# A change to a kernel

A Trainium2 kernel in raw Bass. Each change is traced through the code before it is run; then its result is given, and at the end why.

## The inputs

From the reference program:

~~~python
D_MODEL = 1024
BATCH = 1
SEQ = 256
DEPTH = 1
ATT_HEADS = 8
HEAD_DIM = 64
ATT_WIDTH = ATT_HEADS * HEAD_DIM
CONV_GROUPS = 8
CONV_WIDTH = D_MODEL - ATT_WIDTH
CONV_K = 3
FFN_CONV_K = 3
D_FF = 2816
Q_BLOCK = 128
RMS_EPS = 1e-6
IN_COLS = 3 * ATT_WIDTH + 3 * CONV_WIDTH + 2 * D_MODEL
IN_SPLITS = (ATT_WIDTH, 2 * ATT_WIDTH, 3 * ATT_WIDTH,
             3 * ATT_WIDTH + CONV_WIDTH, 3 * ATT_WIDTH + 2 * CONV_WIDTH,
             3 * ATT_WIDTH + 3 * CONV_WIDTH, 3 * ATT_WIDTH + 3 * CONV_WIDTH + D_MODEL)
GDN_HEADS = 8
GDN_DK = 128
GDN_DV = 128
GDN_CONV = 4
GDN_CHUNK = 64
FOX_HEADS = 8
FOX_DH = 128
FOX_BLOCK = 128
D_FF_2 = 4 * D_MODEL
EPS = 1e-6
GDN_QK_W = GDN_HEADS * GDN_DK
GDN_V_W = GDN_HEADS * GDN_DV
FOX_W = FOX_HEADS * FOX_DH
IN_SPLITS_2 = (GDN_QK_W, GDN_QK_W, GDN_V_W, GDN_V_W, GDN_HEADS, GDN_HEADS,
             FOX_W, FOX_W, FOX_W, FOX_HEADS, D_MODEL, D_MODEL)
N_IN = sum(IN_SPLITS_2)
_drawn_inputs = setup_inputs
def setup_inputs(seed=0):
    out = dict(first_inputs(seed))
    for name, value in second_inputs(seed + 1).items():
        if name != "x":
            out[name + "_2"] = value
    return out
def setup_inputs(seed=0):
    import zlib
    import numpy as np
    out = dict(_drawn_inputs(seed))
    spreads = {}
    factors = {'norm_mix_g_2': 7.848,
     'gdn_norm_g_2': 8.0,
     'fox_q_norm_g_2': 21.394,
     'fox_k_norm_g_2': 8.0,
     'norm_mlp_g_2': 16.811}
    for name, (base, spread) in spreads.items():
        noise = np.random.default_rng([zlib.crc32(name.encode()), seed]).standard_normal(out[name].shape)
        drawn = base * np.exp(spread * noise) if base else spread * noise
        out[name] = __import__('jax').numpy.asarray(drawn.astype(out[name].dtype))
    for name, factor in factors.items():
        out[name] = (out[name] * factor).astype(out[name].dtype)
    return out
~~~

## The kernel

This version passes the check below. Parts that the changes do not touch are left out, as marked.

~~~python
from contextlib import ExitStack
import concourse.bass as bass
from concourse import mybir
F32 = mybir.dt.float32
F32R = mybir.dt.float32r
ALU = mybir.AluOpType
ACT = mybir.ActivationFunctionType
AX = mybir.AxisListType.X
P = 128
T = 256
D = 1024
DC = D // P
NH = 8
DFF1 = 2816
FC1 = DFF1 // P
# ... lines 16 to 19 left out
NRAW = 3
NW = 3
AHEAD = 2
# ... lines 23 to 31 stand in the diff
EXP_LN = "natural_log_exp_and_others"
class Steps:
    def __init__(self, sem, *names):
        self.sem, self.names = sem, names
    def __call__(self, name, n=0):
        return self.sem, n * len(self.names) + self.names.index(name) + 1
class Side:
    def __init__(self):
        self.now = []
    def add(self, work):
        self.now.append(work)
    def tick(self):
        for work in list(self.now):
            if next(work, self) is self:
                self.now.remove(work)
# ... lines 47 to 67 left out
def pause(n):
    for _ in range(n):
        yield
def two_blocks(nc, x, norm_mix_pre, w_in, conv_mix_w, w_att_branch, w_conv_branch, w_out, norm_mix_post,
# ... lines 72 to 75 left out
    with ctx:
        base = 16640
        off = {"p": 0}
        def at(name, shape, o, dt=F32):
# ... lines 80 to 89 left out
        def steps(name, *names):
            return Steps(sem(name), *names)
        RAW = [fixed(f"raw{i}", [P, 2048]) for i in range(NRAW)]
        WH = [fixed(f"wh{i}", [P, 2048], F32R) for i in range(NW)]
        WL = [fixed(f"wl{i}", [P, 2048], F32R) for i in range(NW)]
# ... lines 95 to 97 left out
        ss = fixed("ss", [P, 4])
        rs = fixed("rs", [P, 4])
        factor = fixed("factor", [P, 2])
        XH = fixed("xh", [P, 8, T], F32R)
        XL = fixed("xl", [P, 8, T], F32R)
        XRES = fixed("xres", [P, 2, D])
        XS = fixed("xs", [P, 2, D])
        FG = fixed("fg", [P, 2, D])
# ... lines 106 to 120 left out
        CG = {"mix": 0, "ffn": 8, "mix2": 16, "mlp2": 24, "cmix": 32, "gn": 44, "fq": 45, "fk": 46,
# ... lines 122 to 145 left out
        m1H = reg("m1H", [P, 8, T], 0, F32R, place=STAYS)
        m1L = reg("m1L", [P, 8, T], 8, F32R, place=STAYS)
# ... lines 148 to 152 left out
        GN = reg("gn", [P, D], 52, place=STAYS)
# ... lines 154 to 196 left out
        sgb = [reg(f"sgb{i}", [P, 2, T], 76 + 2 * i, place=MOVES) for i in range(2)]
        f2H = reg("f2H", [P, FC2, T], 0, F32R, place=STAYS)
        f2L = reg("f2L", [P, FC2, T], 32, F32R, place=STAYS)
# ... lines 200 to 206 stand in the diff
            return PS[3 + 2 * a + h][:].rearrange("p (c t) -> p c t", c=4)
        def flat(ap):
            return ap.rearrange("p c t -> p (c t)")
# ... lines 210 to 223 left out
        ld_r, ld_rows, ld_hb, ld_gp, ld_gn, ld_gsw, stored = (
            sem(n) for n in ("ld_r", "ld_rows", "ld_hb", "ld_gp", "ld_gn", "ld_gsw", "stored"))
        N_ROWS = 14
        raw = [sem(f"raw_in{i}") for i in range(NRAW)]
        raw_rest = sem("raw_in_rest")
        hi = steps("w_hi", "half")
        lo = steps("w_lo", "half")
        lop = steps("w_lo_pool", "half")
        mm = steps("mm_end", "part")
# ... lines 233 to 236 left out
        nrs = steps("norm_rstd", "var", "pow")
        nsc = steps("norm_scaled", "lo", "up")
        ntr = steps("norm_turned", "turn")
        xth = steps("x_hi", "hi")
        xtl = steps("x_lo", "lo")
# ... lines 242 to 247 stand in the diff
        prs = steps("post_rstd", "var", "pow")
        px = steps("post_x", "x")
# ... lines 250 to 253 left out
        cva = steps("conv_act", "cc", "y0", "y1", "hi")
# ... lines 255 to 262 left out
        ymd = steps("y_att_dve", "m", "s", "lo")
        ymh = steps("y_att_hi", "hi")
# ... lines 265 to 267 left out
        fpr = steps("up_product", "pr")
# ... lines 269 to 341 left out
        units = []
        frees = []
        def unit_of(src, r0, kc, c0, mode, free=None, k0=0, first=True):
# ... lines 345 to 406 left out
        NU = len(units)
# ... lines 408 to 410 left out
        def halves_of(u):
            kc = units[u][1]
            return (0, (kc + 1) // 2), ((kc + 1) // 2, kc)
        lo_at = {}
        n_lo = [0, 0]
        for u in range(NU):
            for h in range(2):
# ... lines 418 to 443 stand in the diff
            xv = x[0].rearrange("(a p) n -> p a n", p=P)
            chunks = "a (c p) -> (a c) p"
            def weights(u):
                src, s = units[u][0], u % NRAW
                if u >= NRAW:
                    e.wait_ge(*lo_at[u - NRAW, 0])
                    e.wait_ge(*lo_at[u - NRAW, 1])
                e.dma_start(tile_of(RAW, u), src).then_inc(raw[s], 16)
            for a in range(2):
                e.dma_start(XRES[:, a, :], xv[:, a, :]).then_inc(ld_x[a], 16)
            for k, signal in ((0, raw[0]), (4, raw_rest)):
                e.dma_start(tile_of(RAW, 0)[:, k:k + 4, :], units[0][0][:, k:k + 4, :]).then_inc(signal, 16)
# ... lines 456 to 469 left out
                            ).then_inc(ld_rows, 16)
            e.dma_start(R4[0:96, :], gdn_conv_w_2[0].rearrange(chunks, p=P)).then_inc(ld_rows, 16)
# ... lines 472 to 485 stand in the diff
                for a in range(2):
                    e.wait_ge(*fin("x", 2 * i + a))
                    e.dma_start(ov[:, a, 512 * i:512 * i + 512], XRES[:, a, 512 * i:512 * i + 512]).then_inc(stored, 16)
            e.wait_ge(stored, 64)
        def gpsimd(e):
            soon, side = Side(), Side()
# ... lines 492 to 545 left out
            def rstd(pows, a, total, summed):
                e.wait_ge(*summed)
                in_turn()
                signals(e.tensor_scalar(rs[:, a:a + 1], total, 1.0 / D, 1e-6, ALU.mult, ALU.add), pows)
                in_turn()
                signals(e.tensor_tensor(rs[:, 2 + a:3 + a], rs[:, a:a + 1], npow[:, 0:1], ALU.pow), pows)
            def low(u):
                k, kc = halves_of(u)[1]
                H, L, R = (tile_of(t, u)[:, k:kc, :] for t in (WH, WL, RAW))
                e.wait_ge(*hi("half", 2 * u + 1))
                in_turn()
                signals(e.tensor_tensor(L, R, H.bitcast(F32), ALU.subtract), lop)
# ... lines 558 to 560 left out
            def unit(u, at=None, begins=None):
                if u + AHEAD in POOL_HALF:
                    soon.add(later(lambda: low(u + AHEAD), 4))
                for t in range(1, ticks(u) + 1):
                    if t == at:
                        begins()
                    soon.tick()
                    side.tick()
            def part():
                for _ in range(4):
                    soon.tick()
                    side.tick()
# ... lines 573 to 589 left out
            def up_product(i):
                yield from pause(4)
                s = i % 2
                e.wait_ge(*fge("ge", i))
                in_turn()
                signals(e.tensor_tensor(ya[s][:], ya[s][:], yg[s][:], ALU.mult), fpr)
# ... lines 596 to 634 left out
            def o_norm(a):
# ... lines 636 to 638 left out
                signals(e.tensor_tensor(G_fac[:, a, :], G_os[:, a, :], npow[:, 0:8], ALU.pow), onP)
            constants()
            for a in range(2):
                rstd(nrs, a, ss[:, a:a + 1], nsq("sq", a))
            low(0)
            side.add(late_constants())
            for u in range(U_CV):
# ... lines 646 to 660 stand in the diff
                unit(u)
            for a in range(2):
                rstd(prs, a, ss[:, 2 + a:3 + a], pred("sum", 2 + a))
                e.wait_ge(*px("x", 2 + a))
                rstd(nrs, a, ss[:, a:a + 1], nsq("sq", 4 + a))
# ... lines 666 to 691 left out
        def vector(e):
            soon, side = Side(), Side()
            def low(u, h):
                k, kc = halves_of(u)[h]
                H, L, R = (tile_of(t, u)[:, k:kc, :] for t in (WH, WL, RAW))
                e.wait_ge(*hi("half", 2 * u + h))
                e.tensor_tensor(L, R, H.bitcast(F32), ALU.subtract).then_inc(lo.sem)
# ... lines 699 to 705 stand in the diff
            def unit(u, at=None, begins=None):
                if u == 0:
                    soon.add(later(lambda: (low(1, 0), low(1, 1)), 1))
                if u + AHEAD < NU:
                    soon.add(lows(u + AHEAD))
                for t in range(1, ticks(u) + 1):
                    if t == at:
                        begins()
                    soon.tick()
                    side.tick()
            def part(u=None):
                if u is not None:
                    soon.add(lows(u))
                for _ in range(4):
                    soon.tick()
                    side.tick()
            def copy(o, i):
                return e.tensor_copy(o, i)
            def mac(o, i, s, acc):
                return e.scalar_tensor_tensor(o, i, s, acc, ALU.mult, ALU.add)
            def end_of(u, part=1):
                e.wait_ge(*ended(u, part))
            def scaled(n, a):
                e.wait_ge(*nrs("pow", 2 * n + a))
                for k in (0, 512):
                    e.tensor_scalar(XS[:, a, k:k + 512], XRES[:, a, k:k + 512], rs[:, 2 + a:3 + a], None, ALU.mult
                                    ).then_inc(nsc.sem)
            def x_low(n, gcol, c):
                b = 3 + c // 2
                e.wait_ge(*xth("hi", 8 * turn_of(n) + (c | 1)))
                e.scalar_tensor_tensor(XL[:, c, :], PS[b][:, (c % 2) * 256:(c % 2 + 1) * 256], COLS[:, gcol + c:gcol + c + 1],
                                       XH[:, c, :].bitcast(F32), ALU.mult, ALU.subtract).then_inc(xtl.sem)
# ... lines 738 to 744 stand in the diff
                    e.tensor_reduce(ss[:, 2 + a:3 + a], gv_[:, 11, a, 0:2], AX, ALU.add).then_inc(pred.sem)
# ... lines 746 to 763 stand in the diff
                e.wait_ge(*gn("rest"))
                copy(COLS[:, 8:275], PS[7][:, 8:275]).then_inc(cols.sem)
# ... lines 766 to 779 left out
            def conv_mix(i):
# ... lines 781 to 784 left out
                for j in range(2):
                    e.wait_ge(*cva(f"y{j}", i))
                    mac(cvy[:, j, 1:T], pp[:, j, 0:T - 1], wc(j, 1), cvy[:, j, 1:T]).then_inc(cvd.sem)
                    e.wait_ge(*cvd(f"y1{j}", i))
                    mac(cvy[:, j, 2:T], pp[:, j, 0:T - 2], wc(j, 0), cvy[:, j, 2:T]).then_inc(cvd.sem)
            def conv_mix_low(i):
                yield from pause(2)
                e.wait_ge(*cva("hi", i))
                sl = slice(2 * i, 2 * i + 2)
                e.tensor_tensor(ycL[:, sl, :], cvy[:], ycH[:, sl, :].bitcast(F32), ALU.subtract).then_inc(cvd.sem)
            def y_att_low(i):
                sl = slice(2 * i, 2 * i + 2)
                e.wait_ge(*ymh("hi", i))
                e.tensor_tensor(m1L[:, sl, :], mt[i % 2][:], m1H[:, sl, :].bitcast(F32), ALU.subtract).then_inc(ymd.sem)
# ... lines 799 to 805 stand in the diff
                    for d in (1, 2):
# ... lines 807 to 813 stand in the diff
                e.wait_ge(*fhi("hi", i))
                e.tensor_tensor(fL[:, sl, :], ya[i % 2][:], fH[:, sl, :].bitcast(F32), ALU.subtract).then_inc(flo.sem)
            def small_weights_low():
                yield from pause(19)
                e.wait_ge(*gwh("hi"))
                e.tensor_tensor(gswL[:], gsw[:], gswH[:].bitcast(F32), ALU.subtract).then_inc(gwl.sem)
            def small():
# ... lines 821 to 823 left out
                copy(gst[:], ps[0:24, 0:256]).then_inc(sdv.sem)
                yield from pause(6)
                e.wait_ge(*spe("turn"))
                copy(gsm[:], ps[:, 256:304].rearrange("p (a n) -> p a n", a=2)).then_inc(sdv.sem)
# ... lines 828 to 853 left out
                copy(CX[:, 1, :], PS[4][0:NH, 256:512]).then_inc(sdv.sem)
# ... lines 855 to 857 left out
                copy(gv_[:, 2:5].rearrange("p n a h -> p (n a h)"), PS[5][:, 0:48]).then_inc(sdv.sem)
# ... lines 859 to 1035 left out
            def y_gdn_low(i):
                sl = slice(2 * i, 2 * i + 2)
                e.wait_ge(*ygh("hi", i))
# ... lines 1039 to 1045 left out
            copy(COLS[:, 0:8], PS[7][:, 0:8]).then_inc(cols.sem)
# ... lines 1047 to 1058 left out
            for i in range(2):
# ... lines 1060 to 1063 left out
                e.tensor_tensor(flat(pp[:]), main_ps(U_CV + 3 * i + 1), flat(ccs[:]), ALU.mult).then_inc(cvd.sem)
# ... lines 1065 to 1068 left out
                e.tensor_tensor(flat(cvy[:]), main_ps(U_CV + 3 * i + 2), flat(cvy[:]), ALU.mult).then_inc(cvd.sem)
# ... lines 1070 to 1079 left out
            for i in range(4):
# ... lines 1081 to 1085 left out
                if i >= 2:
                    e.wait_ge(*ymd("lo", i - 2))
                e.tensor_tensor(flat(m[:]), main_ps(U_YA + i), flat(sga[:, sl, :]), ALU.mult).then_inc(ymd.sem)
                e.wait_ge(*ymd("m", i))
                e.tensor_tensor(m[:], m[:], mcv[:, sl, :], ALU.add).then_inc(ymd.sem)
                if i < 3:
# ... lines 1092 to 1113 stand in the diff
                unit(v)
            u = U_DN + 5
            unit(u, 5, lambda: post(1, u, 0, 0))
            post(1, u, 0, 1)
            for v in range(U_DN + 6, AHEAD2[0]):
                unit(v)
            part(U_FQ - 1)
# ... lines 1121 to 1137 stand in the diff
            side.add(small())
            part(U_FQ + 4)
            side.add(fox_norm(1))
            part()
# ... lines 1142 to 1174 left out
            for i in range(4):
# ... lines 1176 to 1180 left out
                e.tensor_tensor(flat(v), main_ps(U_YG + i), flat(v), ALU.mult).then_inc(ygd.sem)
# ... lines 1182 to 1187 left out
            def out2(i, a):
                v = XRES[:, a, 512 * i:512 * i + 512]
                end_of(U_WO2 + 2 * i + 1, a)
                e.tensor_tensor(v, v, main_ps(U_WO2 + 2 * i + 1, a), ALU.add).then_inc(w2d.sem)
# ... lines 1192 to 1194 left out
            def last_factor(a):
                f = factor[:, a:a + 1]
                e.wait_ge(*nsq("sq", 6 + a))
                e.tensor_scalar(f, ss[:, a:a + 1], 1.0 / D, 1e-6, ALU.mult, ALU.add).then_inc(f3.sem)
# ... lines 1199 to 1201 left out
                e.tensor_tensor(f, f, rs[:, a:a + 1], ALU.mult).then_inc(f3.sem)
# ... lines 1203 to 1214 left out
            def final(i, a):
# ... lines 1216 to 1218 left out
                mac(v, main_ps(U_DN2 + 8 * i + 7, a), factor[:, a:a + 1], v).then_inc(fin.sem)
# ... lines 1220 to 1224 left out
        def scalar(e):
            soon, side = Side(), Side()
            def high(u, h):
                k, kc = halves_of(u)[h]
# ... lines 1229 to 1236 stand in the diff
            def second_high(u):
                yield
                high(u, 1)
            def unit(u, at=None, begins=None):
                if u == 0:
                    high(1, 0)
                    high(1, 1)
                if u + AHEAD < NU:
                    high(u + AHEAD, 0)
                    soon.add(second_high(u + AHEAD))
                for t in range(1, ticks(u) + 1):
                    if t == at:
                        begins()
                    soon.tick()
                    side.tick()
            def part(u=None):
                if u is not None:
                    high(u, 0)
                    soon.add(second_high(u))
                for _ in range(4):
                    soon.tick()
                    side.tick()
            def end_of(u, part=1):
                e.wait_ge(*ended(u, part))
            def copy(o, i, scale=1.0):
                return e.activation(o, i, ACT.Copy, scale=scale)
# ... lines 1263 to 1267 left out
            def squares(a, spare=XS):
                e.activation(spare[:, a, :], XRES[:, a, :], ACT.Square, accum_out=ss[:, a:a + 1]).then_inc(nsq.sem)
            def x_high(n, gcol, g):
                e.wait_ge(*ntr("turn", 4 * turn_of(n) + g))
# ... lines 1272 to 1274 left out
            def norm(n, gcol):
                for g in range(4):
                    x_high(n, gcol, g)
            def post(p, u, i, a):
                end_of(u, a)
                if p == 1:
# ... lines 1281 to 1288 stand in the diff
                z, O, o = PS[3 + 2 * s], PS[7], 64 * s
                me = att_act[s]
                for i in range(4):
                    yield
                    e.wait_ge(*att_pe[s]("z", i))
                    copy(zs[:], z[:, 0:384]).then_inc(me.sem)
# ... lines 1295 to 1305 left out
                    copy(oH[o:o + 64, i, :], O[o:o + 64, 0:256]).then_inc(me.sem)
                    yield from pause(2)
            def conv_mix_high(i):
                e.wait_ge(*cvd("cb", i))
                copy(ycH[:, 2 * i:2 * i + 2, :], cvy[:]).then_inc(cva.sem)
            def y_att_high(i):
                e.wait_ge(*ymd("s", i))
                copy(m1H[:, 2 * i:2 * i + 2, :], mt[i % 2][:]).then_inc(ymh.sem)
            def up_gelu(i):
# ... lines 1315 to 1319 left out
                copy(fH[:, 2 * i:2 * i + 2, :], ya[i % 2][:]).then_inc(fhi.sem)
            def small_weights_high():
                yield from pause(19)
                e.wait_ge(ld_gsw, 32)
                copy(gswH[:], gsw[:]).then_inc(gwh.sem)
# ... lines 1325 to 1493 left out
            def gate(u, dst, done, f=ACT.Sigmoid):
                end_of(u)
                e.activation(dst, main_ps(u).rearrange("p (c t) -> p c t", c=2), f).then_inc(done.sem)
# ... lines 1497 to 1513 left out
            def keep_half(u, a, dst, kept):
                end_of(u, a)
                copy(dst, main_ps(u, a)).then_inc(kept.sem)
# ... lines 1517 to 1521 left out
            for i in range(2):
# ... lines 1523 to 1526 left out
                copy(flat(ccs[:]), main_ps(U_CV + 3 * i)).then_inc(cva.sem)
# ... lines 1528 to 1530 left out
                if i:
                    e.wait_ge(*cvd("lo", i - 1))
# ... lines 1533 to 1548 left out
            for i in range(4):
                unit(U_YA + i)
                if i < 3:
# ... lines 1552 to 1572 stand in the diff
                    e.activation(dst[:, j, :], main_ps(U_UP + v)[:, j * 256:(j + 1) * 256], ACT.Identity,
# ... lines 1574 to 1579 stand in the diff
                side.add(fox_norm(n))
            for v in range(U_DN, U_DN + 5):
                unit(v)
            u = U_DN + 5
            unit(u, 5, lambda: post(1, u, 0, 0))
            post(1, u, 0, 1)
            for v in range(U_DN + 6, AHEAD2[0]):
                unit(v)
            part(U_FQ - 1)
            part(U_FQ)
            part()
            post(1, U_FQ - 1, 1, 0)
            e.wait_ge(*px("x", 2))
# ... lines 1593 to 1609 stand in the diff
            part()
            side.add(small())
            part(U_FQ + 4)
            keep_fqk(1)
            part()
# ... lines 1615 to 1690 left out
        def tensor(e):
            side = Side()
            def turn(o, i):
                return e.transpose(o, i, ident[:])
            def mul(o, l, r, start=True, stop=True):
                return e.matmul(o, l, r, start=start, stop=stop, skip_group_check=True)
            def unit(u, xh, xl, x_hi=None, x_lo=None, fresh=False, by_parts=False, from_norm=False, at=None, begins=None):
                _, kc, mode, bank, k0, first, done = units[u]
                half = (kc + 1) // 2
                H, L = tile_of(WH, u), tile_of(WL, u)
                every = 3 * 512 // COLUMNS[mode]
# ... lines 1702 to 1704 left out
                order = [(c, q, j) for c in range(2) for q, j in (late if fresh and c == 0 else passes)]
                if from_norm:
                    known = [q for q in range(kc) if by_parts and q < half]
                    order = [(c, q, j) for c in range(2) for q, j in passes if q in known]
# ... lines 1709 to 1715 left out
                ends = [max(n for n, (c, _, _) in enumerate(order) if c == part) for part in range(2)]
                begun = set()
                for n, (c, q, j) in enumerate(order):
# ... lines 1719 to 1721 left out
                    if opens and use >= MAIN and (c == 0 or mode == "A"):
                        e.wait_ge(*frees[use - MAIN])
                    if c == 0:
                        if q in (0, half) and j == 0:
                            e.wait_ge(*hi("half", 2 * u + (q > 0)))
                        if q in (0, half) and j == 2:
                            e.wait_ge(*lo_at[u, int(q > 0)])
# ... lines 1729 to 1738 left out
                    if n == ends[c]:
                        k.then_inc(mm.sem)
# ... lines 1741 to 1745 left out
            def part(u, a, xh, xl, x_hi, x_lo, at=None, begins=None):
                _, kc, _, bank, k0, first, done = units[u]
                half = kc // 2
                H, L = tile_of(WH, u), tile_of(WL, u)
                order = [(q, 0) for q in range(kc)] + [(q, 2) for q in range(half)]
                order += [(q, 1) for q in range(kc)] + [(q, 2) for q in range(half, kc)]
                for n, (q, j) in enumerate(order):
                    if first and n == 0:
                        e.wait_ge(*frees[bank + a - MAIN])
                    if a == 0 and q in (0, half):
                        if j == 0:
                            e.wait_ge(*hi("half", 2 * u + (q > 0)))
                        if j == 2:
                            e.wait_ge(*lo_at[u, int(q > 0)])
                    if j == 0:
                        e.wait_ge(*x_hi(a, k0 + q))
                    if j == 1:
                        e.wait_ge(*x_lo(a, k0 + q))
                    X, W = (xh, xl, xh)[j][:, k0 + q, a * P:(a + 1) * P], (H, H, L)[j][:, q, :]
                    ends = n == len(order) - 1
                    k = e.matmul(main_ps(u, a), X, W, start=first and n == 0, stop=done and ends, skip_group_check=True)
                    if ends:
                        k.then_inc(mm.sem)
                    if n % 3 == 2:
# ... lines 1770 to 1775 stand in the diff
            def settle(bank):
# ... lines 1777 to 1784 stand in the diff
                            e.wait_ge(*nsc(("lo", "up")[c // 4], 2 * n + a))
# ... lines 1786 to 1800 stand in the diff
                    k = turn(PS[3 + c // 2][:, (c % 2) * 256 + a * P:(c % 2) * 256 + (a + 1) * P], XS[:, a, c * P:(c + 1) * P])
                    if a and c % 2:
# ... lines 1803 to 1808 left out
            def x_of(n):
                r = 8 * turn_of(n)
                return dict(x_hi=lambda q: xth("hi", r + q), x_lo=lambda q: xtl("lo", r + q), from_norm=True, by_parts=n == 3)
# ... lines 1812 to 1849 left out
            def small():
                ps, ps4, ps5 = PS[3], PS[4], PS[5]
# ... lines 1852 to 1858 stand in the diff
                yield from pause(7)
                e.wait_ge(*sdv("gst"))
# ... lines 1861 to 2020 left out
            def o_turn():
                e.wait_ge(*onD("sc", 1))
                for i in range(4):
                    for j in range(2):
                        for a in range(2):
                            k = turn(PS[3 + i][:, j * 256 + a * P:j * 256 + (a + 1) * P], oSv[:, a, 2 * i + j, :])
                    k.then_inc(otp.sem)
# ... lines 2028 to 2034 stand in the diff
            side.add(rest_of_gains())
            for i in range(4):
                unit(U_QK + i, XH, XL, **(x_of(0) if i == 0 else {}))
            for u in range(U_V, U_CV):
                unit(u, XH, XL)
            for s in range(2):
                side.add(attention(s))
            for u in range(U_CV, U_GC):
                unit(u, XH, XL)
            for i in range(4):
                unit(U_GC + 2 * i, XH, XL)
                unit(U_GC + 2 * i + 1, ycH, ycL, lambda q: cva("hi", q // 2), lambda q: cvd("lo", q // 2))
            for i in range(4):
                unit(U_GA + i, XH, XL)
# ... lines 2049 to 2078 stand in the diff
                unit(U_FQ + n + 1, XH, XL, at=5, begins=lambda n=n: side.add(fox_norm(n)))
                side.add(fox_norm(n + 1))
            for s in range(2):
# ... lines 2082 to 2133 left out
~~~

## The check

Each version is built for the chip and then run in the instruction-level simulator with its race detector on. The run must end, and the outputs must be finite and agree with the reference within bounds. A version can fail by a data race, a semaphore race, a deadlock, NaN or inf, wrong values, a read of memory that it has not written, or a refusal by the build. The simulator fills memory that was never written with NaN and refuses most reads of bytes that still belong to an earlier tile. The race detector takes semaphore waits and drains, with what follows from them, as order. Queue order serves between TensorE's matmuls and transposes, except in the row-tile case below; on another engine it does not order a compute instruction's write after an earlier compute instruction's read, whatever the distance. It also counts as data races, when nothing orders them, two engines on one PSUM bank and 32-partition quadrant, reads included; two matmuls from different row tiles of one tiling mode into one bank and quadrant; and two Pool instructions in which different Q7 cores both read or both write the same 16 partitions, the cores being counted from each operand's start partition. A wait on an engine's compute instruction covers its earlier compute instructions. Most reads of SBUF or PSUM bytes last written under another tensor's name are refused, padding included.

## Change 1, to the kernel above

~~~diff
--- before.py
+++ after.py
@@ -23,9 +23,8 @@
 MAIN = 3
 STAYS, MOVES = 256, 192
 COLUMNS = {"A": 512, "B": 256}
-WARM = (12, 4, 12)
+WARM = 12
 POOL_HALF = frozenset([0, *range(26, 33), *range(78, 87)])
-LATE_LO = frozenset([33])
 LEVELS = (16, 32, 64)
 LAST = 2
 LO_, UP_ = slice(0, 64), slice(64, 128)
@@ -200,7 +199,7 @@
         rr = [reg(f"rr{i}", [P, 2, T], 64 + 2 * i, place=STAYS) for i in range(3)]
         PS = [ctx.enter_context(nc.psum_tensor(f"ps{i}", [P, 512], F32)) for i in range(8)]
         def turn_of(n):
-            return n - (n > 2)
+            return int(n > 0)
         def x2_part(t, a, h):
             return t[:, 4 * h:4 * h + 4, a * P:(a + 1) * P]
         def x2_ps(a, h):
@@ -242,6 +241,8 @@
         x2t = steps("x2_turned", "t")
         x2h = steps("x2_hi", "hi")
         x2l = steps("x2_lo", "lo")
+        upk = steps("up_first_kept", "k")
+        upt = steps("up_first_turned", "t")
         psq = steps("post_sq", "sq")
         pfg = steps("post_fg", "fg")
         pred = steps("post_sum", "sum")
@@ -418,26 +419,29 @@
                 by = int(h == 1 and u in POOL_HALF)
                 lo_at[u, h] = (lo, lop)[by]("half", n_lo[by])
                 n_lo[by] += 1
-        FIRST_X2 = range(U_FQ + 1, U_FQ + 4)
+        AHEAD1, BEHIND1 = range(U_UP - 2, U_UP), range(U_UP, U_UP + 2)
+        AHEAD2, BEHIND2 = range(U_FQ - 3, U_FQ), range(U_FQ, U_FQ + 3)
+        SPARE = (BEHIND1[1], BEHIND2[0])
+        home, behind = {}, {}
+        for u in range(NU):
+            home[u] = NW if u in SPARE else (u - sum(s < u for s in SPARE)) % NW
+            behind[u] = max((v for v in range(u) if home[v] == home[u]), default=None)
         def buffer_of(t, u):
-            if t is RAW:
-                return RAW[u % NRAW]
-            return t[NW] if u == U_FQ else t[(u - int(u > U_FQ)) % NW]
+            return RAW[u % NRAW] if t is RAW else t[home[u]]
         def tile_of(t, u):
             _, kc, mode = units[u][:3]
             return buffer_of(t, u)[:, 0:kc * COLUMNS[mode]].rearrange("p (k n) -> p k n", n=COLUMNS[mode])
         def ticks(u):
             return units[u][1] * COLUMNS[units[u][2]] // 256
-        AHEAD2, BEHIND2 = range(U_FQ - 3, U_FQ), range(U_FQ, U_FQ + 3)
         ends_at = {}
         for us in ([u] for u in range(NU)):
-            if us[0] in (AHEAD2[0], BEHIND2[0]):
-                us = range(us[0], us[0] + 3)
+            us = next((r for r in (AHEAD1, BEHIND1, AHEAD2, BEHIND2) if us[0] == r[0]), us)
             for a in range(2):
                 for u in us:
                     ends_at.setdefault((u, a), len(ends_at))
         def ended(u, part=1):
             return mm("part", ends_at[u, part])
+        FIRST_UP = (PS[7], PS[3])
         def main_ps(u, a=0):
             return PS[(units[u][3] + a) % MAIN][:]
         def sync(e):
@@ -472,14 +476,22 @@
             for i, v in enumerate((gdn_dt_bias_2, gdn_a_log_2, fox_f_bias_2)):
                 e.dma_start(hb[:, i, :], v[0].partition_broadcast(P)).then_inc(ld_hb, 16)
             e.dma_start(GP[:], norm_mix_post[0].partition_broadcast(P)).then_inc(ld_gp, 16)
-            for u in range(NRAW, U_UP + 3):
+            for u in range(NRAW, U_UP + 1):
+                weights(u)
+            e.wait_ge(*ymd("m", 3))
+            e.dma_start(GN[:], norm_ffn_pre[0].partition_broadcast(P)).then_inc(ld_gn, 16)
+            for u in range(U_UP + 1, U_UP + 5):
                 weights(u)
             e.wait_ge(*px("x", 1))
             e.dma_start(GP[:], norm_ffn_post[0].partition_broadcast(P)).then_inc(ld_gp, 16)
+            e.wait_ge(*nsc("up", 3))
             e.dma_start(GN[:], norm_mix_g_2[0].partition_broadcast(P)).then_inc(ld_gn, 16)
+            for u in range(U_UP + 5, U_UP + 10):
+                weights(u)
+            e.wait_ge(*ended(BEHIND1[1]))
             e.dma_start(gsw[:, :, 0:16], w2[:, GSA:GSA + 16].rearrange("(k p) n -> p k n", p=P)).then_inc(ld_gsw, 16)
             e.dma_start(gsw[:, :, 16:24], w2[:, FFO:FFO + 8].rearrange("(k p) n -> p k n", p=P)).then_inc(ld_gsw, 16)
-            for u in range(U_UP + 3, NU):
+            for u in range(U_UP + 10, NU):
                 weights(u)
             ov = out[0].rearrange("(a p) n -> p a n", p=P)
             for i in range(2):
@@ -646,15 +658,17 @@
                 unit(u)
             for s in range(2):
                 side.add(attention(s))
-            for u in range(U_CV, U_UP):
+            for u in range(U_CV, AHEAD1[0]):
                 unit(u)
-            rstd(prs, 0, ss[:, 2:3], pred("sum", 0))
-            rstd(prs, 1, ss[:, 3:4], pred("sum", 1))
+            low(BEHIND1[0])
             for a in range(2):
+                rstd(prs, a, ss[:, 2 + a:3 + a], pred("sum", a))
                 e.wait_ge(*px("x", a))
                 rstd(nrs, a, ss[:, a:a + 1], nsq("sq", 2 + a))
-            for i in range(FC1):
+            for i in range(2, FC1):
                 unit(U_UP + i)
+                if i == 2:
+                    soon.add(up_product(0))
                 if i % 2:
                     soon.add(up_product(i // 2))
             for u in range(U_DN, AHEAD2[0]):
@@ -699,7 +713,7 @@
             def lows(u):
                 yield
                 low(u, 0)
-                if u in POOL_HALF or u in LATE_LO:
+                if u in POOL_HALF:
                     return
                 yield from pause(3)
                 low(u, 1)
@@ -738,7 +752,11 @@
             def norm(n, gcol):
                 for c in range(8):
                     x_low(n, gcol, c)
-            def post(p, u, i, a):
+            def post_ends(p, a):
+                e.wait_ge(*prs("pow", 2 * p + a))
+                e.wait_ge(*pfg("fg", 4 * p + 2 + a))
+                mac(XRES[:, a, :], FG[:, a, :], rs[:, 2 + a:3 + a], XRES[:, a, :]).then_inc(px.sem)
+            def post(p, u, i, a, ends=True):
                 ps = main_ps(u, a)
                 e.wait_ge(*psq("sq", 4 * p + 2 * i + a))
                 if i:
@@ -746,18 +764,16 @@
                 sl = slice(512 * i, 512 * i + 512)
                 e.wait_ge(ld_gp, 16 * (p + 1))
                 e.tensor_tensor(FG[:, a, sl], ps, GP[:, sl], ALU.mult).then_inc(pfg.sem)
-                if i:
-                    e.wait_ge(*prs("pow", 2 * p + a))
-                    e.wait_ge(*pfg("fg", 4 * p + 2 + a))
-                    mac(XRES[:, a, :], FG[:, a, :], rs[:, 2 + a:3 + a], XRES[:, a, :]).then_inc(px.sem)
-            def x2_scaled(a):
-                e.wait_ge(*nrs("pow", 4 + a))
-                e.wait_ge(ld_gn, 16)
+                if i and ends:
+                    post_ends(p, a)
+            def x2_scaled(n, a):
+                e.wait_ge(*nrs("pow", 2 * n + a))
+                e.wait_ge(ld_gn, 16 * n)
                 for k in (0, 512):
                     e.scalar_tensor_tensor(XS[:, a, k:k + 512], XRES[:, a, k:k + 512], rs[:, 2 + a:3 + a], GN[:, k:k + 512],
                                            ALU.mult, ALU.mult).then_inc(nsc.sem)
-            def x2_low(a, h):
-                e.wait_ge(*x2h("hi", 2 * a + h))
+            def x2_low(n, a, h):
+                e.wait_ge(*x2h("hi", 4 * (n - 1) + 2 * a + h))
                 e.tensor_tensor(x2_part(XL, a, h), x2_ps(a, h), x2_part(XH, a, h).bitcast(F32), ALU.subtract).then_inc(x2l.sem)
             def rest_of_cols():
                 yield from pause(17)
@@ -799,7 +815,7 @@
             def later(work, n):
                 yield from pause(n)
                 work()
-            def up_conv(v):
+            def up_conv(v, every=2):
                 i = v // 2
                 ps, dst, cbase = main_ps(U_UP + v), (ya, yg)[v % 2][i % 2], (CG["cfa"], CG["cfg"])[v % 2]
                 for j in range(2):
@@ -807,7 +823,7 @@
                         c = cbase + FC1 * (2 - d) + 2 * i + j
                         e.wait_ge(*(fca("y1", v) if d == 1 else fcd(f"y1{j}", v)))
                         mac(dst[:, j, d:T], ps[:, j * 256:j * 256 + T - d], COLS[:, c:c + 1], dst[:, j, d:T]).then_inc(fcd.sem)
-                    yield from pause(2)
+                    yield from pause(every)
             def f_low(i):
                 yield from pause(10)
                 sl = slice(2 * i, 2 * i + 2)
@@ -1092,22 +1108,39 @@
                     soon.add(later(lambda i=i: y_att_low(i), 2))
                 else:
                     y_att_low(i)
-            def first_post(i):
-                if i:
-                    low(U_UP + 1, 1)
-                post(0, U_WO + 2 * i + 1, i, 0)
-            for i in range(2):
-                u = U_WO + 2 * i + 1
-                unit(u - 1)
-                unit(u, 5, lambda i=i: first_post(i))
-                post(0, u, i, 1)
-            scaled(1, 0)
-            scaled(1, 1)
-            norm(1, CG["ffn"])
-            soon.add(small_weights_low())
-            for v in range(FC1):
-                unit(U_UP + v)
+            u = U_WO + 1
+            unit(u - 1)
+            unit(u, 5, lambda: post(0, u, 0, 0))
+            post(0, u, 0, 1)
+            part(BEHIND1[0])
+            part()
+            low(BEHIND1[1], 0)
+            low(BEHIND1[1], 1)
+            post(0, AHEAD1[1], 1, 0)
+            x2_scaled(1, 0)
+            post(0, AHEAD1[1], 1, 1, ends=False)
+            x2_low(1, 0, 0)
+            post_ends(0, 1)
+            x2_low(1, 0, 1)
+            low(U_UP + 2, 0)
+            x2_scaled(1, 1)
+            low(U_UP + 2, 1)
+            x2_low(1, 1, 0)
+            x2_low(1, 1, 1)
+            part()
+            part(U_UP + 3)
+            def first_convs():
+                yield from up_conv(0, 1)
+                yield from up_conv(1, 1)
+            def first_up():
+                soon.add(first_convs())
+            for v in range(2, FC1):
+                unit(U_UP + v, 4 if v == 2 else None, first_up)
                 soon.add(up_conv(v))
+                if v == 8:
+                    soon.add(small_weights_low())
+                if v == 2:
+                    soon.add(f_low(0))
                 if v % 2:
                     soon.add(f_low(v // 2))
             for v in range(U_DN, U_DN + 5):
@@ -1121,17 +1154,17 @@
             part(U_FQ)
             part()
             post(1, U_FQ - 1, 1, 0)
-            x2_scaled(0)
+            x2_scaled(2, 0)
             low(U_FQ + 1, 0)
-            x2_low(0, 0)
-            x2_low(0, 1)
+            x2_low(2, 0, 0)
+            x2_low(2, 0, 1)
             post(1, U_FQ - 1, 1, 1)
             low(U_FQ + 1, 1)
             low(U_FQ + 2, 0)
-            x2_scaled(1)
+            x2_scaled(2, 1)
             low(U_FQ + 2, 1)
-            x2_low(1, 0)
-            x2_low(1, 1)
+            x2_low(2, 1, 0)
+            x2_low(2, 1, 1)
             side.add(fox_norm(0))
             part()
             part(U_FQ + 3)
@@ -1229,8 +1262,10 @@
                 s = u % NRAW
                 if h == 0:
                     e.wait_ge(raw[s], 16 * (u // NRAW + 1))
-                    if u >= NW and u != U_FQ:
-                        e.wait_ge(*ended(u - NW - int(u in FIRST_X2)))
+                    if behind[u] is not None:
+                        e.wait_ge(*ended(behind[u]))
+                    elif u == SPARE[0]:
+                        e.wait_ge(*ymd("lo", 3))
                 elif u == 0:
                     e.wait_ge(raw_rest, 16)
                 e.activation(tile_of(WH, u)[:, k:kc, :], tile_of(RAW, u)[:, k:kc, :], ACT.Copy).then_inc(hi.sem)
@@ -1281,8 +1316,8 @@
                     e.wait_ge(*px("x", 1))
                 e.activation(FG[:, a, 512 * i:512 * i + 512], main_ps(u, a), ACT.Square, accum_out=gv_[:, 11, a, i:i + 1]
                              ).then_inc(psq.sem)
-            def x2_high(a, h):
-                e.wait_ge(*x2t("t", 2 * a + h))
+            def x2_high(n, a, h):
+                e.wait_ge(*x2t("t", 4 * (n - 1) + 2 * a + h))
                 copy(x2_part(XH, a, h), x2_ps(a, h)).then_inc(x2h.sem)
             def attention(s):
                 zs, ex, _, d = (att[n][s] for n in range(4))
@@ -1552,21 +1587,34 @@
                     soon.add(later(lambda i=i: y_att_high(i), 0))
                 else:
                     y_att_high(i)
-            for i in range(2):
-                u = U_WO + 2 * i + 1
-                unit(u - 1)
-                unit(u, 5, lambda u=u, i=i: post(0, u, i, 0))
-                post(0, u, i, 1)
-            for a in range(2):
-                e.wait_ge(*px("x", a))
-                squares(a)
-            norm(1, CG["ffn"])
-            soon.add(small_weights_high())
-            for v in range(FC1):
-                unit(U_UP + v)
+            u = U_WO + 1
+            unit(u - 1)
+            unit(u, 5, lambda: post(0, u, 0, 0))
+            post(0, u, 0, 1)
+            part(BEHIND1[0])
+            part(BEHIND1[1])
+            post(0, AHEAD1[1], 1, 0)
+            e.wait_ge(*px("x", 0))
+            squares(0)
+            high(U_UP + 2, 0)
+            post(0, AHEAD1[1], 1, 1)
+            x2_high(1, 0, 0)
+            x2_high(1, 0, 1)
+            e.wait_ge(*px("x", 1))
+            squares(1)
+            high(U_UP + 2, 1)
+            x2_high(1, 1, 0)
+            x2_high(1, 1, 1)
+            def keep_first_up(a):
+                end_of(BEHIND1[1], a)
+                copy(XS[:, a, 0:512], FIRST_UP[a][:]).then_inc(upk.sem)
+            keep_first_up(0)
+            part()
+            part(U_UP + 3)
+            keep_first_up(1)
+            def conv_begins(v):
                 i = v // 2
                 dst, cbase = (ya, yg)[v % 2][i % 2], (CG["cfa"], CG["cfg"])[v % 2] + 2 * FC1 + 2 * i
-                end_of(U_UP + v)
                 if i >= 2:
                     e.wait_ge(*(fpr("pr", i - 2) if v % 2 else flo("lo", i - 2)))
                 for j in range(2):
@@ -1574,6 +1622,16 @@
                                  scale=COLS[:, cbase + j:cbase + j + 1]).then_inc(fca.sem)
                 if v % 2:
                     soon.add(up_gelu(i))
+            def first_up():
+                e.wait_ge(*upt("t"))
+                conv_begins(0)
+                conv_begins(1)
+            for v in range(2, FC1):
+                unit(U_UP + v, 4 if v == 2 else None, first_up)
+                end_of(U_UP + v)
+                conv_begins(v)
+                if v == 8:
+                    soon.add(small_weights_high())
             def keep_fqk(n):
                 a, sl = n % 2, slice(512 * (n % 4 // 2), 512 * (n % 4 // 2) + 512)
                 keep_half(U_FQ + (n | 1), a, (fqm, fkm)[n // 4][:, a, sl], fev)
@@ -1593,17 +1651,17 @@
             squares(0)
             high(U_FQ + 1, 0)
             high(U_FQ + 1, 1)
-            x2_high(0, 0)
+            x2_high(2, 0, 0)
             high(U_FQ + 2, 0)
-            x2_high(0, 1)
+            x2_high(2, 0, 1)
             post(1, U_FQ - 1, 1, 1)
             high(U_FQ + 2, 1)
             e.wait_ge(*px("x", 3))
             squares(1)
             high(U_FQ + 3, 0)
             keep_fqk(0)
-            x2_high(1, 0)
-            x2_high(1, 1)
+            x2_high(2, 1, 0)
+            x2_high(2, 1, 1)
             high(U_FQ + 3, 1)
             exp_ln_table()
             part()
@@ -1770,6 +1828,39 @@
                         side.tick()
                         if n // 3 + 1 == at:
                             begins()
+            def first_up(u, a, at=None, begins=None):
+                H, L = tile_of(WH, u), tile_of(WL, u)
+                o = FIRST_UP[a][:, 256 * (u - U_UP):256 * (u - U_UP) + 256]
+                order = [(q, j) for q in range(8) for j in (0, 2)] + [(q, 1) for q in range(8)]
+                for n, (q, j) in enumerate(order):
+                    if a == 0 and q % 4 == 0:
+                        if j == 0:
+                            e.wait_ge(*hi("half", 2 * u + q // 4))
+                        if j == 2:
+                            e.wait_ge(*lo_at[u, q // 4])
+                    if j == 0:
+                        e.wait_ge(*x2_hi(1, a, q))
+                    if j == 1:
+                        e.wait_ge(*x2_lo(1, a, q))
+                    k = e.matmul(o, (XH, XL, XH)[j][:, q, a * P:(a + 1) * P], (H, H, L)[j][:, q, :], start=n == 0, stop=n == 23,
+                                 skip_group_check=True)
+                    if n == 23:
+                        k.then_inc(mm.sem)
+                    if n % 6 == 5:
+                        side.tick()
+                        if n // 6 + 1 == at:
+                            begins()
+            def first_up_turn(a):
+                e.wait_ge(*upk("k", a))
+                for j in range(2):
+                    if a == 0:
+                        e.wait_ge(*frees[units[U_UP + j][3] - MAIN])
+                    for c in range(2):
+                        k = turn(main_ps(U_UP + j)[:, c * 256 + a * P:c * 256 + (a + 1) * P],
+                                 XS[:, a, j * 256 + c * P:j * 256 + (c + 1) * P])
+                if a:
+                    k.then_inc(upt.sem)
+                    settle(7)
             def warm(n):
                 for _ in range(n):
                     mul(PS[7][:, 0:P], ident[:], ident[:])
@@ -1777,8 +1868,6 @@
                 mul(PS[bank][:, 0:P], ident[0:64, :], ident[0:64, :])
             def norm(n):
                 for a in range(2):
-                    if a and n:
-                        warm(WARM[1])
                     for c in range(8):
                         b, j = 3 + c // 2, c % 2
                         if c in (0, 4):
@@ -1786,15 +1875,17 @@
                         k = turn(PS[b][:, j * 256 + a * P:j * 256 + (a + 1) * P], XS[:, a, c * P:(c + 1) * P])
                         if a and j:
                             k.then_inc(ntr.sem)
-            def x2_turn(a, h):
-                e.wait_ge(*nsc(("lo", "up")[h], 4 + a))
+            def x2_turn(n, a, h):
+                e.wait_ge(*nsc(("lo", "up")[h], 2 * n + a))
                 for c in range(4):
                     k = turn(x2_ps(a, h)[:, c, :], XS[:, a, (4 * h + c) * P:(4 * h + c + 1) * P])
                 k.then_inc(x2t.sem)
-            def x2_hi(a, q):
-                return x2h("hi", 2 * a + q // 4)
-            def x2_lo(a, q):
-                return x2l("lo", 2 * a + q // 4)
+            def x2_hi(n, a, q):
+                return x2h("hi", 4 * (n - 1) + 2 * a + q // 4)
+            def x2_lo(n, a, q):
+                return x2l("lo", 4 * (n - 1) + 2 * a + q // 4)
+            def x2_of():
+                return (lambda a, q: x2_hi(2, a, q)), (lambda a, q: x2_lo(2, a, q))
             def turns_of_out2(i, a):
                 e.wait_ge(*w2s("s", 2 * i + a))
                 for c in range(4 * i, 4 * i + 4):
@@ -1852,7 +1943,7 @@
                 e.wait_ge(*gwh("hi"))
                 e.wait_ge(*gwl("lo"))
                 for q in range(8):
-                    e.wait_ge(*x2_lo(1, q))
+                    e.wait_ge(*x2_lo(2, 1, q))
                     for j, (l, r) in enumerate(((gswH, XH), (gswL, XH), (gswH, XL))):
                         k = e.matmul(ps[0:24, 0:256], l[:, q, :], r[:, q, :], start=q == 0 and j == 0, stop=q == 7 and j == 2)
                 k.then_inc(spe.sem)
@@ -2028,7 +2119,7 @@
                 settle(7)
                 yield
             e.wait_ge(*cst("id"))
-            warm(WARM[2])
+            warm(WARM)
             e.wait_ge(ld_r, 16)
             e.transpose(PS[7][:, 0:8], R1[0:8, :], ident[0:8, 0:8]).then_inc(gn.sem)
             norm(0)
@@ -2049,30 +2140,37 @@
             for i in range(4):
                 unit(U_YA + i, oH, oL, lambda q: att_act[1]("oh", q), lambda q: att_dve[1]("ol", q))
             for i in range(4):
-                unit(U_WO + i, m1H, m1L, lambda q: ymh("hi", q // 2), lambda q: ymd("lo", q // 2), fresh=i < 2)
-            warm(WARM[0])
-            norm(1)
-            for v in range(FC1):
-                unit(U_UP + v, XH, XL, **(x_of(1) if v == 0 else {}))
-                if v == 0:
-                    settle(7)
+                if i < 2:
+                    unit(U_WO + i, m1H, m1L, lambda q: ymh("hi", q // 2), lambda q: ymd("lo", q // 2), fresh=True)
+            for a in range(2):
+                for u in AHEAD1:
+                    part(u, a, m1H, m1L, lambda a, q: ymh("hi", q // 2), lambda a, q: ymd("lo", q // 2))
+            x2_turn(1, 0, 0)
+            x2_turn(1, 0, 1)
+            first_up(BEHIND1[0], 0)
+            first_up(BEHIND1[1], 0, at=3, begins=lambda: x2_turn(1, 1, 0))
+            x2_turn(1, 1, 1)
+            first_up(BEHIND1[0], 1)
+            first_up(BEHIND1[1], 1, at=2, begins=lambda: first_up_turn(0))
+            for v in range(2, FC1):
+                unit(U_UP + v, XH, XL, at=2 if v == 2 else None, begins=lambda: first_up_turn(1))
             for u in range(U_DN, AHEAD2[0]):
                 unit(u, fH, fL, lambda q: fhi("hi", q // 2), lambda q: flo("lo", q // 2))
             for a in range(2):
                 for u in AHEAD2:
                     part(u, a, fH, fL, lambda a, q: fhi("hi", q // 2), lambda a, q: flo("lo", q // 2),
-                         at=3 if (u, a) == (U_FQ - 1, 1) else None, begins=lambda: x2_turn(0, 0))
-            x2_turn(0, 1)
-            part(U_FQ, 0, XH, XL, x2_hi, x2_lo)
-            part(U_FQ + 1, 0, XH, XL, x2_hi, x2_lo)
+                         at=3 if (u, a) == (U_FQ - 1, 1) else None, begins=lambda: x2_turn(2, 0, 0))
+            x2_turn(2, 0, 1)
+            part(U_FQ, 0, XH, XL, *x2_of())
+            part(U_FQ + 1, 0, XH, XL, *x2_of())
             side.add(fox_norm(0))
-            part(U_FQ + 2, 0, XH, XL, x2_hi, x2_lo, at=3, begins=lambda: x2_turn(1, 0))
-            x2_turn(1, 1)
-            part(U_FQ, 1, XH, XL, x2_hi, x2_lo)
+            part(U_FQ + 2, 0, XH, XL, *x2_of(), at=3, begins=lambda: x2_turn(2, 1, 0))
+            x2_turn(2, 1, 1)
+            part(U_FQ, 1, XH, XL, *x2_of())
             side.add(small())
-            part(U_FQ + 1, 1, XH, XL, x2_hi, x2_lo)
+            part(U_FQ + 1, 1, XH, XL, *x2_of())
             side.add(fox_norm(1))
-            part(U_FQ + 2, 1, XH, XL, x2_hi, x2_lo)
+            part(U_FQ + 2, 1, XH, XL, *x2_of())
             for n in range(2, 8, 2):
                 if n > 2:
                     unit(U_FQ + n, XH, XL)
~~~

### Trace

1. Hunks in order.
- Constants: `WARM` becomes a scalar, `LATE_LO` goes; `turn_of` gives 0 or 1; new semaphores `upk`, `upt`.
- Buffer map: `home`/`behind` replace the U_FQ shift; `ends_at` gains AHEAD1 and BEHIND1; `FIRST_UP = (PS[7], PS[3])`.
- Sync: GN is loaded twice, from `norm_ffn_pre` and then `norm_mix_g_2`; gsw moves later.
- Pool: `low(BEHIND1[0])`, rstd order by a, up loop from 2.
- Vector: `post_ends`, `x2_scaled(n, a)`, `x2_low(n, a, h)`, new first-FFN sequence.
- Scalar: waits in `high` by `behind`, `x2_high(n, ...)`, `keep_first_up`, `conv_begins`.
- Tensor: `first_up`, `first_up_turn`, `x2_*` take n; norm(1) goes.

2. Numbering. The old `LATE_LO = 33` beside `low(U_UP + 1, 1)` gives U_UP = 32. AHEAD1 is 30, 31 and BEHIND1 is 32, 33. `home`: 30→0, 31→1, 32→2, 33→slot 3, 34→0, 35→1, 36→2. `behind`: 32→29, 33→none, 34→30, 35→31, 36→32, and U_FQ→33. Each `high` waits `ended(behind[u])` with part 1, the last use of the slot. Unit 33 waits `ymd("lo", 3)` instead. Where slot 3 lies is in lines left out.

3. Does `mm` count the right instruction? The counts run (30,0), (31,0), (30,1), (31,1), then (32,0), (33,0), (32,1), (33,1). The tensor code runs `for a ... for u in AHEAD1`, then first_up in exactly that order, one increment each at the last matmul. They agree.

4. Is `lo` still counted in unit order on each engine? Vector: `part(BEHIND1[0])` gives low(32,0) only, since 32 is in POOL_HALF. Then come 33/0, 33/1, 34/0, 34/1, and `part(U_UP + 3)` gives 35/0 at its tick 2. low(35,1) falls on tick 1 of unit 34, ahead of low(36,0) on tick 2. Pool: unit(29) is the last and queues low(31) four ticks in; then low(32) directly. The lop order is 0, 26..32. `hi` runs 32, 33, 34, 35, 36 as well. The counts hold.

5. Can sync stall the chain? Weights 3..32 precede the wait `ymd("m", 3)`, which needs unit 27. Weights 33..36 need lo of 30..33, all issued before `px("x", 1)` is needed by anything that waits on them. After px 1 and `nsc("up", 3)`, weights 37..41 need lo 34..38. gsw then waits `ended(33)`, long past. small_weights_high waits `ld_gsw` 19 ticks after unit 40, in unit 43, whose raw (42+) does not gate gsw. No cycle.

6. GN reload. `ld_gn` reaches 16, awaited by `x2_scaled(1, a)`; the second DMA follows `nsc("up", 3)`. The nsc counts: scaled(0) uses n 0, 1; x2_scaled(1) uses 2, 3; so index 3 is the last read of the first GN. x2_scaled(2) waits 32. The earlier load lands at 52 once `ymd("m", 3)` is met; the tenant it replaces is in lines left out.

7. Is there a cross wait between Pool, Vector and Scalar around the two rows? Scalar: post(…,0), px 0, squares(0), high(34,0), post(…,1). Vector: post(…,0) with px 0, x2_scaled(1,0) on `nrs pow 2`, post(…,1) without its end, x2_low(1,0,0), post_ends(0,1), x2_low(1,0,1). Pool: prs 0, px 0, nrs 0, prs 1, px 1, nrs 1. prs 1 needs pred 1, issued by Vector before post_ends. x2_low(1,0,0) needs Scalar's x2_high, which follows post(…,1), and TensorE's turn, which follows parts 30 and 31. squares(1) follows px 1 and x2_high(1,0,1). Every wait points backward. rs[:, 2+a] is overwritten for nrs only after `px`, the last reader.

8. PS[3]: `x2_ps(0, 0)` is PS[3], and first_up(…,1) writes it. first_up(32,0) waits `x2_lo(1,0,q)` for all q, and `x2_low` itself waited `x2h`, so both readers of PS[3] are finished. PS[7]: prior readers wrote oH and oL, which the YA units awaited. Units 32 and 33 share a bank; the PSUM page of the Trainium skill says `first_mm` clears bits, not data, so 33's start is harmless after 32's group has closed. `settle(7)` sits after the wait on `upk("k", 1)`, and `upk` 0 came earlier, so PS[7] has been copied out.

9. XS reuse. `copy(XS[:, a, 0:512], FIRST_UP[a][:])` overwrites bytes that x2_turn(1, a, ·) read. Scalar waited on x2t through `x2_high(1, 1, 1)` for all four turns. first_up_turn reads them after `upk`. Columns `j * 256 + c * P` match o at 256·(u − U_UP), and the destination `c * 256 + a * P` is the layout conv_begins expects. The next XS write is Scalar's squares(0) in the second block, after Scalar awaited `upt`.

10. Destination banks. first_up_turn(0) waits `frees[use - MAIN]` for both j. With use b+4 and b+5 these are posts of WO banks b+1 and b+2; unit 34 takes b+3. Unit 35 waits frees of bank b+4, given by up_conv(0). first_convs starts on tick 4 of unit 34 and runs v0 j0, v0 j1, v1 j0, v1 j1 on ticks 4..7, so fcd order holds before up_conv(2). Scalar's wait on `upt` at its tick 4 follows high(36,0), high(36,1) and keep_first_up(1); TensorE issues the turn at tick 2 of unit 34, needing hi/lo of 34, its bank's `frees` and `upk("k", 1)`. No circle.

11. Tails: up_product(0), f_low(0) and up_gelu(0) precede their successors; conv_begins(4) waits flo 0, reached in unit 36. norm(3) uses turn_of = 1, and the removed norm(1) leaves xth at 8 per turn, so 8·1 is right. XH and XL for unit 34 need no waits, as first_up awaited every q for both a.

12. Weighing: no printed line gives a missing order, a wrong count or a cycle. What remains open is the placement of slot 3 and GN against their earlier tenants, in lines left out, with waits that look fitted to those tenants. The riskiest new access is the PS[3] matmul after the x2 reads, closed by `e.wait_ge(*x2_lo(1, a, q))` in first_up(32, 0). The forecast is that the version passes.

Verdict before the run: it passes the check (chance of passing: 77 in 100).

### Result

The version passed the check. It also gave the right result on a Trainium2 chip.

## Why change 1 passed

A near version failed with a data race:

~~~text
RaceCondition: Single-core race (core 0)
WRITE(gsw_120) without proper synchronization with prior op READ(wl3_123) which is PE instruction #1338, but this WRITE is only synchronized with PE instructions through #1298. The current op is SDMA packets on HWDGE queue of SP (qSPDynamicHW) engines 0,1,2,3,4,5,6,7,8,9,10,11,12,13,14,15 (#61 on engine 0).
Prior Instruction I-5832 :  PE Matmult out=[dt.float32@ps7_set+256:[[512, 128], [1, 256]]] in=[dt.float32r@wl3_123_set+1792:[[2048, 128], [1, 256]], dt.float32r@xh_64_set+1792:[[2048, 128], [1, 128]]] start_tensor_calc=False stop_tensor_calc=False tile_size=(128, 128) tile_position=(0, 0) 
[cut]
~~~

From that version to this one (the hunks that bear on the fault; 2 others are left out):

~~~diff
--- before.py
+++ after.py
@@ -487,7 +487,10 @@
             e.wait_ge(*nsc("up", 3))
             e.dma_start(GN[:], norm_mix_g_2[0].partition_broadcast(P)).then_inc(ld_gn, 16)
+            for u in range(U_UP + 5, U_UP + 10):
+                weights(u)
+            e.wait_ge(*ended(BEHIND1[1]))
             e.dma_start(gsw[:, :, 0:16], w2[:, GSA:GSA + 16].rearrange("(k p) n -> p k n", p=P)).then_inc(ld_gsw, 16)
             e.dma_start(gsw[:, :, 16:24], w2[:, FFO:FFO + 8].rearrange("(k p) n -> p k n", p=P)).then_inc(ld_gsw, 16)
-            for u in range(U_UP + 5, NU):
+            for u in range(U_UP + 10, NU):
                 weights(u)
             ov = out[0].rearrange("(a p) n -> p a n", p=P)
@@ -1125,13 +1128,16 @@
             x2_low(1, 1, 0)
             x2_low(1, 1, 1)
-            soon.add(small_weights_low())
             part()
             part(U_UP + 3)
+            def first_convs():
+                yield from up_conv(0, 1)
+                yield from up_conv(1, 1)
             def first_up():
-                for v in range(2):
-                    soon.add(up_conv(v))
+                soon.add(first_convs())
             for v in range(2, FC1):
                 unit(U_UP + v, 4 if v == 2 else None, first_up)
                 soon.add(up_conv(v))
+                if v == 8:
+                    soon.add(small_weights_low())
                 if v == 2:
                     soon.add(f_low(0))
@@ -1604,5 +1610,4 @@
                 copy(XS[:, a, 0:512], FIRST_UP[a][:]).then_inc(upk.sem)
             keep_first_up(0)
-            soon.add(small_weights_high())
             part()
             part(U_UP + 3)
@@ -1626,4 +1631,6 @@
                 end_of(U_UP + v)
                 conv_begins(v)
+                if v == 8:
+                    soon.add(small_weights_high())
             def keep_fqk(n):
                 a, sl = n % 2, slice(512 * (n % 4 // 2), 512 * (n % 4 // 2) + 512)
~~~

The weak point was the fourth weight slot. `SPARE` now gives unit 33 slot `NW`, and the message shows a `gsw` write conflicting with a read of `wl3`, so the two overlap; their placement is not printed. Before the change only U_FQ used that slot, after the small weights.

The line that states the needed order is `e.wait_ge(*ended(BEHIND1[1]))` ahead of the `gsw` loads. `ended` defaults to part 1, so unit 33's last matmul for a = 1 is done. By the code, the `weights` loop moved ahead of the loads gives the same order: `weights(41)` waits for the `lo` halves of unit 38, and Scalar issues `high(38)` only after `keep_first_up(1)` has waited for that matmul.

In the near version the last wait before the loads was `nsc("up", 3)`. The named matmul writes ps7+256 from wl3+1792 and xh+1792: unit 33, a = 0, q = 7, j = 2. It is the 16th of its 24. Counting 24 for unit 32 gives 1298 + 24 + 16 = 1338, so #1298 fits the last turn of `x2_turn(1, 0, 1)`, the newest PE work that `nsc("up", 3)` implies.

The moved helpers matter too. Weights 37 to 41 now precede `gsw`, and 41 needs both `lo` halves of 38. The old `small_weights_high` would reach its `ld_gsw` wait in unit 35, before Scalar issues `high(38)` in unit 36: likely a deadlock (not run). Adding it after unit 40 avoids that. The overlap comes from the message, the order from the code.

The trace in hindsight. Step 5 comes nearest to deciding: it quotes the `gsw` wait on `ended(33)`, but tests it only for a stall ("long past", "No cycle") and does not ask which bytes it guards. Step 12 leaves "the placement of slot 3" open, and that is where the near version broke. The access it calls riskiest, the PS[3] matmul, is closed by its quoted wait, but is not the one that failed nearby. Steps 2, 6, 10 and 12 rest partly on left-out placements or `frees` lines. The pass settles the doubts on slot 3 and GN for the simulator's check, and the chip run gave right results.

To carry over. When a change gives a weight slot an earlier user, check that a DMA into memory overlapping that slot waits for the last matmul that reads it, and that the added wait does not hold loads needed to reach it.
